# A change to a kernel

A Trainium2 kernel in Tile for eight cores. Each change is traced through the code before it is run; then its result is given, and at the end why.

## The inputs

From the reference program:

~~~python
D_MODEL = 1024
BATCH = 1
SEQ = 1024
DEPTH = 1
MEM_LEN = 256
RMS_EPS = 1e-6
SB_HEADS = 16
SB_HEAD_DIM = 64
SB_WIDTH = SB_HEADS * SB_HEAD_DIM
SB_BLOCK = 128
SSM_EXPAND = 2
SSM_INNER = SSM_EXPAND * D_MODEL
SSM_HEAD_DIM = 64
SSM_HEADS = SSM_INNER // SSM_HEAD_DIM
SSM_GROUPS = 4
SSM_STATE = 128
SSM_CONV = 4
SSM_CHUNK = 128
SSM_CONV_DIM = SSM_INNER + 2 * SSM_GROUPS * SSM_STATE
XA_HEADS = 4
XA_HEAD_DIM = D_MODEL // XA_HEADS
FFN_HIDDEN = ((8 * D_MODEL + 767) // 768) * 256
IN_SIZES = (SB_WIDTH, SB_WIDTH, SB_WIDTH, SSM_INNER, SSM_CONV_DIM, SSM_HEADS, D_MODEL, D_MODEL)
IN_WIDTH = 3 * SB_WIDTH + SSM_INNER + SSM_CONV_DIM + SSM_HEADS + 2 * D_MODEL
kernel_name = "hybrid_stickbreak_ssd_gated_block"
~~~

The reference program's inputs, by name, type and shape, before any split over the cores:

~~~text
x: bfloat16 [1, 1024, 1024]
mem: bfloat16 [1, 256, 1024]
g_pre_mix: bfloat16 [1, 1024]
w_in: bfloat16 [1, 1024, 10272]
conv_w: bfloat16 [1, 4, 3072]
conv_b: bfloat16 [1, 3072]
dt_bias: bfloat16 [1, 32]
a_log: bfloat16 [1, 32]
d_skip: bfloat16 [1, 32]
g_ssm_norm: bfloat16 [1, 2048]
w_br_att: bfloat16 [1, 1024, 1024]
w_br_ssm: bfloat16 [1, 2048, 1024]
w_mix_out: bfloat16 [1, 1024, 1024]
g_post_mix: bfloat16 [1, 1024]
g_pre_xa: bfloat16 [1, 1024]
g_mem: bfloat16 [1, 1024]
w_xq: bfloat16 [1, 1024, 1024]
w_xkv: bfloat16 [1, 1024, 2048]
w_xo: bfloat16 [1, 1024, 1024]
g_post_xa: bfloat16 [1, 1024]
g_pre_ffn: bfloat16 [1, 1024]
w_gu: bfloat16 [1, 1024, 5632]
w_down: bfloat16 [1, 2816, 1024]
g_post_ffn: bfloat16 [1, 1024]
~~~

## The kernel

This version passes the check below.

~~~python
from concourse import mybir
import concourse.bass as bass
from concourse.libnrt import PhysicalAddress
from concourse.replica_groups import get_dma_mask_from_physical, logical_to_physical_core_id
from contextlib import ExitStack
BF = mybir.dt.bfloat16
HF = mybir.dt.float16
F32 = mybir.dt.float32
AF = mybir.ActivationFunctionType
ALU = mybir.AluOpType
AX = mybir.AxisListType
GROUPS = [list(range(8))]
EPS = 1e-6
def input_shard_spec():
    ax = ("core_a", "core_b", "hbm")
    return {"dt_bias": (None, ax), "a_log": (None, ax), "d_skip": (None, ax)}
def kernel(tc, ins, outs):
    nc = tc.nc
    with ExitStack() as es:
        _body(nc, tc, ins, outs, es)
def _body(nc, tc, ins, outs, es):
    A = lambda k: ins[k]
    x_d, mem_d, w_in = A("x"), A("mem"), A("w_in")
    pid = nc.sync.partition_id()
    act, dve, pool_e, pe = nc.scalar, nc.vector, nc.gpsimd, nc.tensor
    cst = es.enter_context(tc.sbuf_pool(name="cst", bufs=1))
    wp = es.enter_context(tc.sbuf_pool(name="wp", bufs=10))
    ps = es.enter_context(tc.psum_pool(name="ps", bufs=1))
    def big(dt=F32, name="big"):
        return ps.tile([128, 1024], dt, name=name, tag="big", bufs=2)
    def mm(dt=F32, name="mm"):
        return ps.tile([128, 512], dt, name=name, tag="mm", bufs=3)
    def wide(name, dt=HF):
        return ps.tile([128, 1024], dt, name=name, tag="mm", bufs=3)
    def wtile(shape, dt=BF, name="w"):
        return wp.tile(shape, dt, name=name, tag="w")
    def kxn(ap2d):
        return ap2d.rearrange("(k p) c -> p k c", p=128)
    def const(shape, dt, name):
        return cst.tile(shape, dt, name=name)
    def after(inst, prior):
        tc.add_manual_dep(inst.ins, prior.ins.name, mybir.DependencyInfo(mybir.DependencyClass.NoSync, mybir.DependencyReason.DATA), reason="order")
    def wait_for(inst, prior):
        tc.add_manual_dep(inst.ins, prior.ins.name, mybir.DependencyInfo(mybir.DependencyClass.Sync, mybir.DependencyReason.DATA), reason="order")
    dma = nc.sync.dma_start
    xh = [wtile([128, 4, 1024], name=f"x{h}") for h in range(2)]
    xsrc = x_d[0].rearrange("(h q p) c -> h p q c", h=2, p=128)
    act.dma_start(out=xh[0][:, 0, :], in_=xsrc[0, :, 0, :])
    dma(out=xh[0][:, 1, :], in_=xsrc[0, :, 1, :])
    dma(out=xh[0][:, 2:4, :], in_=xsrc[0, :, 2:4, :])
    rowa = const([128, 128], BF, "rowa")
    dve.memset(rowa[:], 0.0)
    dma(out=rowa[0:8, :], in_=A("g_pre_mix")[0].rearrange("(r c) -> r c", c=128))
    def row_load(name, src_row, n):
        t = const([128, n], BF, name)
        dma(out=t[:], in_=src_row.to_broadcast([128, n]))
        return t
    def wcols(t, lo, n, off):
        dma(out=t[:, :, lo:lo + n], in_=kxn(w_in[0, :, bass.ds(off, n)]))
    wqk = wtile([128, 8, 256], name="wqk")
    wcols(wqk, 0, 128, pid * 128)
    wcols(wqk, 128, 128, pid * 128 + 1024)
    for q in (0, 2):
        dma(out=xh[1][:, q:q + 2, :], in_=xsrc[1, :, q:q + 2, :])
    alog = row_load("alog", A("a_log")[0:1, :], 4)
    wvz = wtile([128, 8, 388], name="wvz")
    wcols(wvz, 0, 128, pid * 128 + 2048)
    wcols(wvz, 128, 256, pid * 256 + 3072)
    wcols(wvz, 384, 4, pid * 4 + 8192)
    dtb = row_load("dtb", A("dt_bias")[0:1, :], 4)
    dskip = row_load("dskip", A("d_skip")[0:1, :], 4)
    wx = wtile([128, 8, 512], name="wx")
    wcols(wx, 0, 256, pid * 256 + 5120)
    wcols(wx, 256, 128, (pid // 2) * 128 + 7168)
    wcols(wx, 384, 128, (pid // 2) * 128 + 7680)
    onesf = const([128, 128], F32, "onesf")
    pool_e.memset(onesf[:], 1.0)
    ident = const([128, 128], HF, "ident")
    pool_e.affine_select(out=ident[:], in_=onesf[:], pattern=[[-1, 128]], compare_op=ALU.is_equal, fill=0.0, base=0, channel_multiplier=1)
    identb = const([128, 128], BF, "identb")
    pool_e.affine_select(out=identb[:], in_=onesf[:], pattern=[[-1, 128]], compare_op=ALU.is_equal, fill=0.0, base=0, channel_multiplier=1)
    ones = const([128, 128], HF, "ones")
    dve.memset(ones[:], 1.0)
    def keep_busy(n, lhsT):
        for _ in range(n):
            p = ps.tile([128, 512], F32, name="idle", tag="acc", bufs=1)
            pe.matmul(out=p[:], lhsT=lhsT, rhs=ones[:].unsqueeze(1).to_broadcast([128, 4, 128]), start=True, stop=True)
    keep_busy(9, ones[:])
    mhalf = const([128, 8], F32, "mhalf")
    dve.memset(mhalf[:], -0.5)
    warm = const([128, 8], F32, "warm")
    act.activation(out=warm[:], in_=mhalf[:], func=AF.Square)
    triu = const([128, 128], HF, "triu")
    pool_e.affine_select(out=triu[:], in_=onesf[:], pattern=[[1, 128]], compare_op=ALU.is_ge, fill=0.0, base=0, channel_multiplier=-1)
    nones = const([128, 128], HF, "nones")
    dve.memset(nones[:], -1.0)
    ntril = const([128, 128], HF, "ntril")
    pool_e.affine_select(out=ntril[:], in_=nones[:], pattern=[[-1, 128]], compare_op=ALU.is_ge, fill=0.0, base=0, channel_multiplier=1)
    stril = const([128, 128], HF, "stril")
    pool_e.affine_select(out=stril[:], in_=onesf[:], pattern=[[-1, 128]], compare_op=ALU.is_gt, fill=0.0, base=0, channel_multiplier=1)
    cmean = const([128, 2], BF, "cmean")
    dve.memset(cmean[:], 1.0 / 1024)
    cola = const([128, 8], F32, "cola")
    tp = mm(BF, "tprow")
    pe.transpose(out=tp[:, 0:128], in_=rowa[:], identity=identb[:])
    dve.tensor_copy(out=cola[:], in_=tp[:, 0:8])
    kvall = const([128, 8, 512], HF, "kvall")
    gat = const([128, 8, 2, 128], HF, "gat")
    yrecv = const([128, 8, 256], HF, "yrecv")
    orecv = const([128, 8, 128], HF, "orecv")
    def exchange(out_t, in_t, kind):
        with tc.collective(replica_groups=GROUPS, shared_outs=[out_t], sems=1) as cc:
            (recv,) = cc.sems
            kw = {"repeat": "R p f -> S p R f"} if kind == "ag" else {"rearrange": "R p S f -> S p R f"}
            inc = cc.remote_dma_broadcast_einops(out_t, in_t, remote_sem=recv, **kw)
            cc.wait_inc(recv, 16, acquire=[out_t])
    pows = []
    evacs = []
    def rms_pow(pool, mean, n, name, eng=pool_e):
        r = pool.tile([128, n], F32, name=name, tag="rp" + str(n), bufs=4)
        pows.append(eng.tensor_scalar(out=r[:], in0=mean, scalar1=EPS, scalar2=None, op0=ALU.add))
        r2 = pool.tile([128, n], F32, name=name + "p", tag="rq" + str(n), bufs=4)
        pows.append(pool_e.tensor_tensor(out=r2[:], in0=r[:], in1=mhalf[:, 0:n], op=ALU.pow))
        return r2
    mx = ExitStack()
    mp = mx.enter_context(tc.sbuf_pool(name="mix", bufs=1))
    mb = mx.enter_context(tc.sbuf_pool(name="ssd", bufs=1))
    kz = mp.tile([128, 2, 1024], HF, name="kz")
    dve.memset(kz[64:128, 0, :].bitcast(F32), 0.0)
    dve.memset(kz[0:64, 1, :].bitcast(F32), 0.0)
    vz = mp.tile([128, 8, 128], HF, name="vz")
    xraw = mb.tile([128, 4, 1027], HF, name="xraw", tag="xr")
    dve.memset(xraw[:, :, 0:3], 0.0)
    memt = wtile([128, 2, 1024], name="memt")
    hT = [wtile([128, 8, 512], HF, name=f"hT{h}") for h in range(2)]
    def stats(src, nm):
        sq = mp.tile([128, 1024], BF, name=f"sq{nm}", tag="wt", bufs=7)
        ss = mb.tile([128, 1], F32, name=f"ss{nm}", tag="ss", bufs=4)
        act.activation(out=sq[:], in_=src, func=AF.Square, scale=1.0 / 32, accum_out=ss[:])
        return rms_pow(mb, ss[:], 1, f"r{nm}")
    def scale_t(src, r2, nm):
        dr = mb.tile([128, 128], HF, name=f"dr{nm}", tag="dr", bufs=2)
        evacs.append(dve.tensor_scalar(out=dr[:], in0=ident[:], scalar1=r2[:, 0:1], scalar2=None, op0=ALU.mult))
        t = big(F32, "tpx")
        for k in range(8):
            pe.matmul(out=t[:, k * 128:(k + 1) * 128], lhsT=src[:, k * 128:(k + 1) * 128], rhs=dr[:], start=True, stop=True)
        return t
    def evac_t(t, dst, gcols):
        g = gcols.unsqueeze(2).to_broadcast([128, 8, 128])
        evacs.append(dve.tensor_tensor(out=dst, in0=t[:].rearrange("p (k t) -> p k t", k=8), in1=g, op=ALU.mult))
    def norm_transpose(src, nm, dst, gcols):
        evac_t(scale_t(src, stats(src, nm), nm), dst, gcols)
    qT = mp.tile([128, 1024], HF, name="qT")
    zsi = mb.tile([128, 8, 256], HF, name="zsi")
    dtr = mb.tile([128, 8, 4], F32, name="dtr")
    def proj_half(w, lo, j, name):
        p = mm(F32, name)
        for k in range(8):
            pe.matmul(out=p[:], lhsT=w[:, k, lo:lo + 128], rhs=hT[j][:, k, :], start=(k == 0), stop=(k == 7))
        return p
    xsrc_ = lambda n: xh[n // 4][:, n % 4, :]
    xdst_ = lambda n: hT[n // 4][:, :, (n % 4) * 128:(n % 4 + 1) * 128]
    def xtile(n):
        norm_transpose(xsrc_(n), f"x{n}", xdst_(n), cola[:])
    def proj_vz(c):
        j, i = c // 4, c % 4
        p = mm(F32, "pvz")
        for k in range(8):
            pe.matmul(out=p[:, 0:388], lhsT=hT[j][:, k, i * 128:(i + 1) * 128], rhs=wvz[:, k, :], start=(k == 0), stop=(k == 7))
        act.activation(out=vz[:, c, :], in_=p[:, 0:128], func=AF.Copy)
        dve.tensor_tensor(out=dtr[:, c, :], in0=p[:, 384:388], in1=dtb[:], op=ALU.add)
        act.activation(out=zsi[:, c, :], in_=p[:, 128:384], func=AF.Copy)
    xr, xt = {}, {}
    for step, n in (("s", 0), ("s", 1), ("t", 0), ("s", 2), ("t", 1), ("e", 0), ("s", 3), ("t", 2), ("e", 1), ("t", 3), ("e", 2), ("e", 3)):
        if step == "s":
            xr[n] = stats(xsrc_(n), f"x{n}")
        elif step == "t":
            xt[n] = scale_t(xsrc_(n), xr[n], f"x{n}")
        else:
            evac_t(xt[n], xdst_(n), cola[:])
    for seq in (evacs, pows):
        for a, b in zip(seq[:-1], seq[1:]):
            after(b, a)
    dma(out=memt[:], in_=mem_d[0].rearrange("(a p) c -> p a c", p=128))
    memT = wtile([128, 8, 256], HF, name="memT")
    wg = wtile([128, 8, 512], name="wg")
    wcols(wg, 0, 128, pid * 128 + 8224)
    wcols(wg, 128, 128, pid * 128 + 9248)
    rows = const([128, 128], BF, "rows")
    dve.memset(rows[:], 0.0)
    w_rows = {}
    r = 0
    for nm, n in (("g_mem", 8), ("g_pre_xa", 8), ("g_pre_ffn", 8), ("g_ssm_norm", 16), ("g_post_mix", 8), ("g_post_xa", 8)):
        dma(out=rows[r:r + n, :], in_=A(nm)[0].rearrange("(r c) -> r c", c=128))
        w_rows[nm] = r
        r += n
    seg_off = [pid * 256, pid * 256 + 128, 2048 + (pid // 2) * 128, 2560 + (pid // 2) * 128]
    r_cw = r
    for s in range(4):
        dma(out=rows[r:r + 4, :], in_=A("conv_w")[0, :, bass.ds(seg_off[s], 128)])
        r += 4
    r_cb = r
    for s in range(4):
        dma(out=rows[r:r + 1, :], in_=A("conv_b")[0:1, bass.ds(seg_off[s], 128)])
        r += 1
    wxkv = A("w_xkv")
    dma(out=wg[:, :, 256:384], in_=kxn(wxkv[0, :, bass.ds(pid * 128, 128)]))
    dma(out=wg[:, :, 384:512], in_=kxn(wxkv[0, :, bass.ds(pid * 128 + 1024, 128)]))
    xres = const([128, 1024], BF, "xres")
    dma(out=xres[:], in_=x_d[0, bass.ds(pid * 128, 128), :])
    gpf = row_load("gpf", A("g_post_ffn")[0:1, :], 1024)
    for j in range(2):
        sl = slice(j * 512, (j + 1) * 512)
        p = proj_half(wqk, 0, j, "pq")
        act.activation(out=qT[:, sl], in_=p[:], func=AF.Copy, scale=0.125)
        if j == 0:
            xtile(4)
        p = proj_half(wqk, 128, j, "pk")
        act.activation(out=kz[0:64, 0, sl], in_=p[0:64, :], func=AF.Copy)
        act.activation(out=kz[64:128, 1, sl], in_=p[64:128, :], func=AF.Copy)
        if j == 0:
            xtile(5)
        if j == 1:
            cols = const([128, 128], F32, "cols")
            tp = mm(BF, "tprow2")
            pe.transpose(out=tp[:, 0:128], in_=rows[:], identity=identb[:])
            dve.tensor_copy(out=cols[:], in_=tp[:, 0:128])
            gcols = lambda nm: cols[:, w_rows[nm]:w_rows[nm] + 8]
        for i in range(4):
            proj_vz(j * 4 + i)
            if j == 0 and i < 2:
                xtile(6 + i)
            if j == 1 and i in (1, 2):
                norm_transpose(memt[:, i - 1, :], f"m{i - 1}", memT[:, :, (i - 1) * 128:i * 128], gcols("g_mem"))
    na = mb.tile([128, 4], F32, name="na")
    act.activation(out=na[:], in_=alog[:], func=AF.Exp)
    def scores(ch, b, off, out_t, stop):
        for h in range(2):
            pe.matmul(out=out_t[:, h * 512 + off:(h + 1) * 512], lhsT=kz[:, h, b * 128:(b + 1) * 128], rhs=qT[:, ch * 512 + off:(ch + 1) * 512], start=True, stop=stop)
    def view(t, off):
        return t[:].rearrange("p (h t) -> p h t", h=2)[:, :, off:512]
    def diag_mask(ap):
        return pool_e.affine_select(out=ap, in_=ap, pattern=[[0, 2], [1, 128]], compare_op=ALU.is_gt, fill=0.0, base=0, channel_multiplier=-1)
    blocks = [(ch, b, max(0, b - 4 * ch) * 128) for ch in range(2) for b in range(4 * ch + 3, -1, -1)]
    gate = mb.tile([128, 8, 2, 128], HF, name="gate", tag="gate", bufs=1)
    bcT = mb.tile([128, 2, 1024], HF, name="bcT")
    xsT = mb.tile([128, 2, 1024], HF, name="xsT")
    L, convd, dvo, softs = {}, {}, {}, []
    def pass1(ch, b, off):
        t = big(F32, "z1")
        scores(ch, b, off, t, True)
        l = mp.tile([128, 2, 512 - off], BF, name=f"L{ch}_{b}")
        softs.append(act.activation(out=l[:], in_=view(t, off), func=AF.Softplus))
        if b >= 4 * ch:
            diag_mask(l[:, :, 0:128])
        L[ch, b] = l
    def conv_half(s, j, adder=pool_e):
        p = proj_half(wx, s * 128, j, "pxr")
        act.activation(out=xraw[:, s, 3 + j * 512:515 + j * 512], in_=p[:], func=AF.Copy)
        if j == 0:
            return
        tap, ops = [], []
        for k in range(4):
            tk = mp.tile([128, 1024], HF, name=f"tap{k}", tag="wt", bufs=7)
            td = dve.tensor_scalar(out=tk[:], in0=xraw[:, s, k:k + 1024], scalar1=cols[:, r_cw + s * 4 + k:r_cw + s * 4 + k + 1], scalar2=None, op0=ALU.mult)
            tap.append(tk)
            ops.append(td)
        ad = adder.tensor_tensor(out=tap[0][:], in0=tap[0][:], in1=tap[1][:], op=ALU.add)
        if adder is dve:
            ops.append(ad)
        ops.append(dve.tensor_tensor(out=tap[2][:], in0=tap[2][:], in1=tap[3][:], op=ALU.add))
        cv = mp.tile([128, 1024], HF, name=f"cv{s}", tag="wt", bufs=7)
        ops.append(dve.tensor_tensor(out=cv[:], in0=tap[0][:], in1=tap[2][:], op=ALU.add))
        convd[s] = cv
        dvo[s] = ops
    def conv_act(s):
        dst = bcT[:, s - 2, :] if s >= 2 else xsT[:, s, :]
        return act.activation(out=dst, in_=convd[s][:], func=AF.Silu, bias=cols[:, r_cb + s:r_cb + s + 1])
    for i, (s, j) in enumerate([(2, 0), (2, 1), (3, 0), (3, 1), (0, 0), (0, 1)]):
        pass1(*blocks[2 * i])
        pass1(*blocks[2 * i + 1])
        conv_half(s, j, dve if s == 0 else pool_e)
    dt = mb.tile([128, 8, 4], F32, name="dt")
    last_sp = act.activation(out=dt[:], in_=dtr[:], func=AF.Softplus)
    for si in softs:
        after(last_sp, si)
    conv_half(1, 0)
    conv_half(1, 1)
    silus = [conv_act(2), conv_act(3), conv_act(0)]
    for q in range(2):
        silus.append(act.activation(out=zsi[:, q * 4:(q + 1) * 4, :], in_=zsi[:, q * 4:(q + 1) * 4, :], func=AF.Silu))
    silus.append(conv_act(1))
    for si in silus:
        after(si, last_sp)
    def chain(seq):
        for a, b in zip(seq[:-1], seq[1:]):
            after(b, a)
    adt = mb.tile([128, 32], HF, name="adt")
    a3 = adt[:].rearrange("p (c h) -> p c h", c=8)
    dvq = [dve.scalar_tensor_tensor(out=a3, in0=dt[:], scalar=-1.0, in1=na[:].unsqueeze(1).to_broadcast([128, 8, 4]), op0=ALU.mult, op1=ALU.mult)]
    adtm = [mb.tile([128, 8, 128], HF, name=f"adtm{q}") for q in range(4)]
    def fill_adtm(eng, q):
        return eng.tensor_tensor(out=adtm[q][:], in0=stril[:].unsqueeze(1).to_broadcast([128, 8, 128]), in1=adt[:, q * 8:(q + 1) * 8].unsqueeze(2).to_broadcast([128, 8, 128]), op=ALU.mult)
    fill_adtm(pool_e, 2)
    fill_adtm(pool_e, 3)
    dvq.append(fill_adtm(dve, 0))
    dvq += dvo[0]
    cbm = mb.tile([128, 8, 128], HF, name="cbm")
    peq = []
    for q in range(2):
        pc = mm(F32, "pc")
        for i in range(4):
            c = q * 4 + i
            peq.append(pe.matmul(out=pc[:, i * 128:(i + 1) * 128], lhsT=bcT[:, 0, c * 128:(c + 1) * 128], rhs=bcT[:, 1, c * 128:(c + 1) * 128], start=True, stop=True))
        dvq.append(dve.tensor_tensor(out=cbm[:, q * 4:(q + 1) * 4, :], in0=pc[:].rearrange("p (c t) -> p c t", c=4), in1=triu[:].unsqueeze(1).to_broadcast([128, 4, 128]), op=ALU.mult))
    kvm = mb.tile([128, 512], HF, name="kvm")
    p = mm(F32, "pkv")
    for k in range(8):
        peq.append(pe.matmul(out=p[:, 0:256], lhsT=wg[:, k, 256:384], rhs=memT[:, k, :], start=(k == 0), stop=(k == 7)))
    dvq.append(dve.tensor_copy(out=kvm[:, 0:256], in_=p[:, 0:256]))
    p = mm(F32, "pvm")
    for i in range(2):
        for k in range(8):
            peq.append(pe.matmul(out=p[:, i * 128:(i + 1) * 128], lhsT=memT[:, k, i * 128:(i + 1) * 128], rhs=wg[:, k, 384:512], start=(k == 0), stop=(k == 7)))
    dvq.append(dve.tensor_copy(out=kvm[:, 256:512], in_=p[:, 0:256]))
    exchange(kvall[:], kvm[:], "ag")
    dvq += dvo[1]
    btok = mb.tile([128, 8, 128], HF, name="btok")
    t = wide("tb")
    for c in range(8):
        peq.append(pe.transpose(out=t[:, c * 128:(c + 1) * 128], in_=bcT[:, 0, c * 128:(c + 1) * 128], identity=ident[:]))
    dvq.append(dve.tensor_copy(out=btok[:], in_=t[:].rearrange("p (c f) -> p c f", c=8)))
    dcol = const([128, 2], F32, "dcol")
    for h in range(2):
        after(pool_e.tensor_copy(out=dcol[h * 64:(h + 1) * 64, :], in_=dskip[h * 64:(h + 1) * 64, h:4:2]), pows[-1])
    dgD = mb.tile([128, 2, 128], HF, name="dgD")
    for s in range(2):
        after(dve.tensor_scalar(out=dgD[:, s, :], in0=ident[:], scalar1=dcol[:, s:s + 1], scalar2=None, op0=ALU.mult), evacs[-1])
    pac = mm(F32, "pac")
    peq.append(pe.matmul(out=pac[:, 0:32], lhsT=triu[:], rhs=adt[:], start=True, stop=True))
    peq.append(pe.matmul(out=pac[:, 32:64], lhsT=ones[:], rhs=adt[:], start=True, stop=True))
    ex = mb.tile([128, 96], F32, name="ex")
    dvq.append(dve.tensor_copy(out=ex[:, 0:64], in_=pac[:, 0:64]))
    dvq.append(dve.tensor_tensor(out=ex[:, 64:96], in0=ex[:, 32:64], in1=ex[:, 0:32], op=ALU.subtract))
    expi = act.activation(out=ex[:], in_=ex[:], func=AF.Exp)
    for si in silus:
        after(expi, si)
    eac = lambda c: ex[:, c * 4:c * 4 + 4]
    edc = lambda c: ex[:, 32 + c * 4:36 + c * 4]
    dte = ex[:, 64:96]
    b4 = lambda ap: ap.unsqueeze(2).to_broadcast([128, 4, 64])
    v4 = lambda ap: ap.rearrange("p (h f) -> p h f", h=4)
    xdw = mb.tile([128, 2, 8, 256], HF, name="xdw", tag="xr")
    for s in range(2):
        t = wide("txs")
        for c in range(8):
            peq.append(pe.transpose(out=t[:, c * 128:(c + 1) * 128], in_=xsT[:, s, c * 128:(c + 1) * 128], identity=ident[:]))
        dtq = dt[:, :, 2 * s:2 * s + 2].unsqueeze(3).to_broadcast([128, 8, 2, 64])
        dvq.append(dve.tensor_tensor(out=xdw[:, 0, :, s * 128:(s + 1) * 128].rearrange("p c (h f) -> p c h f", h=2), in0=t[:].rearrange("p (c h f) -> p c h f", c=8, h=2), in1=dtq, op=ALU.mult))
    dvq.append(fill_adtm(dve, 1))
    chain(dvq)
    chain(peq[:-8])
    for c in range(7):
        pool_e.tensor_tensor(out=v4(xdw[:, 1, c, :]), in0=v4(xdw[:, 0, c, :]), in1=b4(dte[:, c * 4:c * 4 + 4]), op=ALU.mult)
    xT = const([128, 8, 128], HF, "xT")
    def residual_t():
        t = wide("tpx", BF)
        for k in range(8):
            pe.transpose(out=t[:, k * 128:(k + 1) * 128], in_=xres[:, k * 128:(k + 1) * 128], identity=identb[:])
        dve.tensor_copy(out=xT[:], in_=t[:].rearrange("p (k t) -> p k t", k=8))
    y = mb.tile([128, 8, 256], HF, name="y")
    prevs = [None]
    def decay(c):
        pd = mm(F32, "pd")
        for h in range(4):
            pe.matmul(out=pd[:, h * 128:(h + 1) * 128], lhsT=adtm[c // 2][:, c % 2 * 4 + h, :], rhs=triu[:], start=True, stop=True)
        dk = mb.tile([128, 4, 128], HF, name="dk", tag="dk", bufs=2)
        di = act.activation(out=dk[:], in_=pd[:].rearrange("p (h t) -> p h t", h=4), func=AF.Exp)
        after(di, expi)
        M = mb.tile([128, 4, 128], HF, name="M", tag="M", bufs=2)
        dve.tensor_tensor(out=M[:], in0=dk[:], in1=cbm[:, c, :].unsqueeze(1).to_broadcast([128, 4, 128]), op=ALU.mult)
        return M
    def chunk(c, M):
        po = mm(F32, "po")
        for s in range(2):
            pe.matmul(out=po[:, s * 128:(s + 1) * 128], lhsT=xsT[:, s, c * 128:(c + 1) * 128], rhs=dgD[:, s, :], start=True, stop=False)
            for h in (2 * s, 2 * s + 1):
                pe.matmul(out=po[:, h * 64:(h + 1) * 64], lhsT=M[:, h, :], rhs=xdw[:, 0, c, h * 64:(h + 1) * 64], start=False, stop=(h == 2 * s + 1))
        if c > 0:
            pe.matmul(out=po[:, 256:512], lhsT=bcT[:, 1, c * 128:(c + 1) * 128], rhs=prevs[0][:], start=True, stop=True)
            yo = mb.tile([128, 256], HF, name="yo", tag="yo", bufs=2)
            dve.tensor_tensor(out=v4(yo[:]), in0=v4(po[:, 256:512]), in1=b4(eac(c)), op=ALU.mult)
            yt = mb.tile([128, 256], HF, name="yt", tag="yt", bufs=2)
            dve.tensor_tensor(out=yt[:], in0=yo[:], in1=po[:, 0:256], op=ALU.add)
            dve.tensor_tensor(out=y[:, c, :], in0=yt[:], in1=zsi[:, c, :], op=ALU.mult)
        else:
            dve.tensor_tensor(out=y[:, c, :], in0=po[:, 0:256], in1=zsi[:, c, :], op=ALU.mult)
        if c < 7:
            pst = mm(F32, "pst")
            pe.matmul(out=pst[:, 0:256], lhsT=btok[:, c, :], rhs=xdw[:, 1, c, :], start=True, stop=True)
            nprev = mb.tile([128, 256], HF, name="prevh", tag="prevh", bufs=2)
            if c == 0:
                dve.tensor_copy(out=nprev[:], in_=pst[:, 0:256])
            else:
                dp = mb.tile([128, 256], HF, name="dp", tag="dp", bufs=2)
                pool_e.tensor_tensor(out=v4(dp[:]), in0=v4(prevs[0][:]), in1=b4(edc(c)), op=ALU.mult)
                dve.tensor_tensor(out=nprev[:], in0=dp[:], in1=pst[:, 0:256], op=ALU.add)
            prevs[0] = nprev
    oT = mp.tile([128, 8, 128], HF, name="oT")
    st = {}
    def flush(keep, top):
        acc = st["acc"]
        while len(st["pend"]) > keep:
            bb, oo, ww = st["pend"].pop(0)
            for tb in range(oo // 128, 4):
                for h in range(2):
                    st["done"] += 1
                    lo = tb * 128 + h * 64
                    mi = pe.matmul(out=acc[:, lo:lo + 64], lhsT=ww[:, h, tb * 128:(tb + 1) * 128], rhs=vz[:, bb, h * 64:(h + 1) * 64], start=(st["done"] == 1), stop=(st["done"] == 8 * top - 4))
                    if "tpy" in st:
                        after(mi, st["tpy"])
    def sums0():
        t = mb.tile([128, 2, 1024], BF, name="S0", tag="gate", bufs=1)
        s1, s0 = t[:, :, 0:256], t[:, :, 256:640]
        l3, l2, l1 = (L[0, b][:] for b in (3, 2, 1))
        dve.tensor_copy(out=s1[:, :, 0:128], in_=l2[:, :, 0:128])
        dve.tensor_tensor(out=s1[:, :, 128:256], in0=l2[:, :, 128:256], in1=l3, op=ALU.add)
        dve.tensor_copy(out=s0[:, :, 0:128], in_=l1[:, :, 0:128])
        dve.tensor_tensor(out=s0[:, :, 128:384], in0=l1[:, :, 128:384], in1=s1, op=ALU.add)
        st["S0"] = {3: None, 2: l3, 1: s1, 0: s0}
    def block2(ch, b, off):
        top = 4 * ch + 3
        if b == top:
            st["S"] = mp.tile([128, 2, 512], BF, name="S", tag="S", bufs=1) if ch else None
            st["acc"] = ps.tile([128, 512], F32, name="oacc", tag="acc", bufs=1)
            st["done"], st["pend"] = 0, []
        S, acc = st["S"], st["acc"]
        soff = off + 128 if b >= 4 * ch else 0
        t = big(F32, "z2")
        l = L[ch, b]
        scores(ch, b, off, t, False)
        for h in range(2):
            lo = h * 512
            last = soff >= 512
            pe.matmul(out=t[:, lo + off:lo + 512], lhsT=ntril[:], rhs=l[:, h, :], start=False, stop=last)
            if not last:
                st["last"] = pe.matmul(out=t[:, lo + soff:lo + 512], lhsT=nones[:], rhs=S[:, h, soff:512] if ch else st["S0"][b][:, h, :], start=False, stop=True)
        w = mp.tile([128, 2, 512], HF, name="w", tag="wt", bufs=7)
        after(act.activation(out=w[:, :, off:512], in_=view(t, off), func=AF.Exp), expi)
        if b >= 4 * ch:
            st["mask"] = diag_mask(w[:, :, off:off + 128])
            if (ch, b) == (0, 3):
                after(st["rg"], st["mask"])
        if b > 0 and ch:
            if b >= 4 * ch:
                dve.tensor_copy(out=S[:, :, off:off + 128], in_=l[:, :, 0:128])
                if off + 128 < 512:
                    dve.tensor_tensor(out=S[:, :, off + 128:512], in0=S[:, :, off + 128:512], in1=l[:, :, 128:], op=ALU.add)
            else:
                dve.tensor_tensor(out=S[:], in0=S[:], in1=l[:], op=ALU.add)
        st["pend"].append((b, off, w))
        if b == 0 and ch == 0:
            group_t()
        if b != top:
            flush(0 if b == 0 else 2, top)
        if b == 0:
            ot = mp.tile([128, 4, 128], HF, name="ot", tag="ot", bufs=1)
            act.copy(out=ot[:], in_=acc[:].rearrange("p (s t) -> p s t", s=4))
            t = mm(HF, "tpo")
            for tb in range(4):
                pe.transpose(out=t[:, tb * 128:(tb + 1) * 128], in_=ot[:, tb, :], identity=ident[:])
            dve.tensor_copy(out=oT[:, ch * 4:(ch + 1) * 4, :], in_=t[:].rearrange("p (s t) -> p s t", s=4))
    ynT = wtile([128, 16, 128], HF, name="ynT")
    yg = yrecv[:].rearrange("p r f -> p (r f)")
    rgs = []
    def group_stats():
        for half in range(2):
            ssg = mb.tile([128, 2], F32, name=f"ssg{half}")
            for g in range(2):
                src = yg[:, (half * 2 + g) * 512:(half * 2 + g + 1) * 512]
                jk = mp.tile([128, 512], BF, name="jk", tag="wt", bufs=7)
                if half == 0 and g == 0:
                    act.activation(out=jk[:], in_=src, func=AF.Square, scale=512 ** -0.5, accum_out=ssg[:, g:g + 1])
                else:
                    dve.scalar_tensor_tensor(out=jk[:], in0=src, scalar=1.0 / 512, in1=src, op0=ALU.mult, op1=ALU.mult, accum_out=ssg[:, g:g + 1])
            rgs.append(rms_pow(mb, ssg[:], 2, f"rg{half}"))
            st["stats"] = pows[-2]
            st.setdefault("rg", pows[-2])
        for g in range(4):
            gs_ = yg[:, g * 512:(g + 1) * 512]
            dve.tensor_scalar(out=gs_, in0=gs_, scalar1=rgs[g // 2][:, g % 2:g % 2 + 1], scalar2=None, op0=ALU.mult)
    def group_t():
        for g in range(4):
            t = mm(HF, "tpy")
            for k in range(4):
                st["tpy"] = pe.transpose(out=t[:, k * 128:(k + 1) * 128], in_=yg[:, (g * 4 + k) * 128:(g * 4 + k + 1) * 128], identity=ident[:])
                after(st["tpy"], st["last"])
            c0 = w_rows["g_ssm_norm"] + g * 4
            if g == 3:
                for k in range(4):
                    act.activation(out=ynT[:, g * 4 + k, :], in_=t[:, k * 128:(k + 1) * 128], func=AF.Copy, scale=cols[:, c0 + k:c0 + k + 1])
            else:
                gb = cols[:, c0:c0 + 4].unsqueeze(2).to_broadcast([128, 4, 128])
                dve.tensor_tensor(out=ynT[:, g * 4:(g + 1) * 4, :], in0=t[:].rearrange("p (k t) -> p k t", k=4), in1=gb, op=ALU.mult)
    def gate_half(g, j):
        p = proj_half(wg, g * 128, j, "pg")
        ti = act.activation(out=gate[:, j * 4:(j + 1) * 4, g, :], in_=p[:].rearrange("p (s t) -> p s t", s=4), func=AF.Tanh, scale=0.5)
        after(ti, expi)
    gates = [(g, j) for g in range(2) for j in range(2)]
    order = [blk for blk in blocks if blk[0] == 1] + [blk for blk in blocks if blk[0] == 0]
    Ms = {0: decay(0)}
    nb = 0
    for step in "BCBGCCBGCBCGBTGXSCBCCYBBNBBBB":
        if step == "B":
            block2(*order[nb])
            nb += 1
        elif step == "C":
            c = len(Ms) - 1
            if c < 7:
                Ms[c + 1] = decay(c + 1)
            else:
                Ms[8] = None
            chunk(c, Ms[c])
        elif step == "G":
            gate_half(*gates.pop(0))
        elif step == "T":
            residual_t()
        elif step == "X":
            exchange(gat[:].rearrange("p r g t -> p r (g t)"), gate[:].rearrange("p s g t -> p s (g t)"), "a2a")
        elif step == "Y":
            exchange(yrecv[:], y[:], "a2a")
        elif step == "N":
            group_stats()
        else:
            sums0()
    exchange(orecv[:], oT[:], "a2a")
    mx.close()
    tp_ = es.enter_context(tc.sbuf_pool(name="tok", bufs=1, reuse_waits="tile"))
    wq = es.enter_context(tc.sbuf_pool(name="wq", bufs=4, reuse_waits="tile"))
    loads = []
    def wload(name, src, k0, nk, c0, ncols, second=False):
        t = wq.tile([128, nk, ncols], BF, name=name, tag="wq") if second else wtile([128, nk, ncols], name=name)
        d = dma(out=t[:], in_=kxn(src[0, k0 * 128:(k0 + nk) * 128, c0:c0 + ncols]))
        if loads:
            after(d, loads[-1])
        loads.append(d)
        return t
    wss = [wload(f"wss{i}", A("w_br_ssm"), i * 4, 4, 0, 1024) for i in range(4)]
    wat = [wload(f"wat{i}", A("w_br_att"), i * 4, 4, 0, 1024) for i in range(2)]
    wmx = [wload(f"wmx{i}", A("w_mix_out"), i * 4, 4, 0, 1024) for i in range(2)]
    wxq = [wload(f"wxq{i}", A("w_xq"), i * 4, 4, 0, 1024, i == 1) for i in range(2)]
    wait_for(loads[-1], st["stats"])
    wxo = [wload(f"wxo{i}", A("w_xo"), i * 4, 4, 0, 1024, True) for i in range(2)]
    pe_last = [None]
    junk = tp_.tile([128, 512], BF, name="junk")
    def mm_cm(out_t, w_of, rhs_of, ks, m0, nm, nk):
        for m in range(nm):
            for k in ks:
                pe_last[0] = pe.matmul(out=out_t[:, m * 128:(m + 1) * 128], lhsT=w_of(k, m0 + m), rhs=rhs_of(k), start=(k == 0), stop=(k == nk - 1))
    def mm_split(w_of, rhs_of, name, alt=False):
        ts = [(big if alt else mm)(F32, name + str(h))[:, 0:512] for h in range(2)]
        for k0 in (0, 4):
            for h in range(2):
                for m in range(4):
                    for k in range(k0, k0 + 4):
                        pe.matmul(out=ts[h][:, m * 128:(m + 1) * 128], lhsT=w_of(k, h * 4 + m), rhs=rhs_of(k), start=(k == 0 and m == 0), stop=(k == 7 and m == 3))
        return ts
    wsel = lambda w: (lambda k, m: w[k // 4][:, k % 4, m * 128:(m + 1) * 128])
    gview = lambda g, h: gat[:, h * 4:(h + 1) * 4, g, :]
    v44 = lambda ap: ap.rearrange("p (m t) -> p m t", m=4)
    ms = [tp_.tile([128, 4, 128], F32, name=f"ms{h}") for h in range(2)]
    mgT = [tp_.tile([128, 4, 128], HF, name=f"mgT{h}") for h in range(2)]
    for h in range(2):
        t = mm(F32, "pbs")
        mm_cm(t, wsel(wss), lambda k: ynT[:, k, :], range(16), h * 4, 4, 16)
        if h == 0:
            wait_for(loads[-1], pe_last[0])
        gate_op = dve.scalar_tensor_tensor(out=ms[h][:], in0=gview(1, h), scalar=1.0, in1=v44(t[:]), op0=ALU.add, op1=ALU.mult)
    for h in range(2):
        t = mm(F32, "pba")
        mm_cm(t, wsel(wat), lambda k: orecv[:, k, :], range(8), h * 4, 4, 8)
        ta = tp_.tile([128, 4, 128], F32, name="ta", tag="ta", bufs=2)
        dve.scalar_tensor_tensor(out=ta[:], in0=gview(0, h), scalar=1.0, in1=v44(t[:]), op0=ALU.add, op1=ALU.mult)
        dve.tensor_tensor(out=mgT[h][:], in0=ta[:], in1=ms[h][:], op=ALU.add)
    def token_factor(sq, name):
        p = mm(F32, name)
        for k in range(8):
            pe.matmul(out=p[:, 0:1], lhsT=sq[k // 4][:, k % 4, :], rhs=cmean[:, 0:1], start=(k == 0), stop=(k == 7))
        return rms_pow(tp_, p[:, 0:1], 1, name, dve)
    def row_of(rr, name, prior=None):
        d = tp_.tile([128, 128], HF, name=name + "d", tag="dgr", bufs=2)
        dve.tensor_scalar(out=d[:], in0=ident[:], scalar1=rr[:, 0:1], scalar2=None, op0=ALU.mult)
        p = mm(F32, name)
        pi = pe.matmul(out=p[:, 0:128], lhsT=ones[:], rhs=d[:], start=True, stop=True)
        if prior is not None:
            after(pi, prior)
        rb = tp_.tile([128, 128], HF, name=name + "b", tag="rb", bufs=2)
        dve.tensor_copy(out=rb[:], in_=p[:, 0:128])
        return rb
    bc4 = lambda ap: ap.unsqueeze(2).to_broadcast([128, 4, 128])
    def post_norm(ts, base, g_post, g_pre, name, half=1.0):
        halves = lambda dt_, nm: [tp_.tile([128, 4, 128], dt_, name=f"{name}{nm}{h}", tag=f"{nm}{h}", bufs=2) for h in range(2)]
        u, sq, xn, hx, sq2 = halves(HF, "u"), halves(BF, "q"), halves(HF, "n"), halves(HF, "h"), halves(BF, "p")
        ops = []
        for h in range(2):
            act.activation(out=sq[h][:], in_=v44(ts[h]), func=AF.Square, scale=half)
            if h == 0:
                dve.scalar_tensor_tensor(out=u[0][:], in0=v44(ts[0]), scalar=half, in1=bc4(gcols(g_post)[:, 0:4]), op0=ALU.mult, op1=ALU.mult)
        tf = token_factor(sq, name + "f")
        after(dve.scalar_tensor_tensor(out=u[1][:], in0=v44(ts[1]), scalar=half, in1=bc4(gcols(g_post)[:, 4:8]), op0=ALU.mult, op1=ALU.mult), pows[-2])
        keep_busy(3, sq[1][:, 3, :])
        rb = row_of(tf, name + "r")
        keep_busy(2, rb[:])
        for h in range(2):
            ops.append(dve.tensor_tensor(out=u[h][:], in0=u[h][:], in1=rb[:].unsqueeze(1).to_broadcast([128, 4, 128]), op=ALU.mult))
            ops.append(dve.tensor_tensor(out=xn[h][:], in0=u[h][:], in1=base[h], op=ALU.add))
            for k in range(4):
                g = gcols(g_pre)[:, h * 4 + k:h * 4 + k + 1]
                if k == 3:
                    act.activation(out=hx[h][:, k, :], in_=xn[h][:, k, :], func=AF.Copy, scale=g)
                else:
                    ops.append(dve.tensor_scalar(out=hx[h][:, k, :], in0=xn[h][:, k, :], scalar1=g, scalar2=None, op0=ALU.mult))
        for a, b in zip(ops[:-1], ops[1:]):
            after(b, a)
        for h in range(2):
            act.activation(out=sq2[h][:], in_=xn[h][:], func=AF.Square)
        return [t_[:] for t_ in xn], hx, sq2
    ts = mm_split(wsel(wmx), lambda k: mgT[k // 4][:, k % 4, :], "pmix")
    x1, h2, sq2 = post_norm(ts, [xT[:, 0:4, :], xT[:, 4:8, :]], "g_post_mix", "g_pre_xa", "x1", 0.5)
    r2 = token_factor(sq2, "f2")
    ts = mm_split(wsel(wxq), lambda k: h2[k // 4][:, k % 4, :], "pxq", True)
    r2s = tp_.tile([128, 1], F32, name="r2s")
    r2n = tp_.tile([128, 1], F32, name="r2n")
    dve.tensor_scalar(out=r2n[:], in0=r2[:, 0:1], scalar1=-1.0 / 16, scalar2=None, op0=ALU.mult)
    dve.tensor_scalar(out=r2s[:], in0=r2[:, 0:1], scalar1=1.0 / 16, scalar2=None, op0=ALU.mult)
    xqT = [tp_.tile([128, 4, 128], HF, name=f"xqT{h}") for h in range(2)]
    act.activation(out=xqT[0][:], in_=v44(ts[0]), func=AF.Copy)
    act.activation(out=xqT[1][:], in_=v44(ts[1]), func=AF.Copy)
    pT = [tp_.tile([128, 2, 128], HF, name=f"pT{h}") for h in range(4)]
    xoT = [tp_.tile([128, 4, 128], HF, name=f"xoT{h}") for h in range(2)]
    scs, pexs, dens = [], [], []
    for h in range(4):
        if h < 2:
            sc = big(F32, "psc")
        else:
            sc = mm(F32, "psc") if h == 2 else ps.tile([128, 512], F32, name="psc", tag="acc", bufs=1)
        for j in range(2):
            pe.matmul(out=sc[:, 0:256], lhsT=xqT[h // 2][:, (2 * h + j) % 4, :], rhs=kvall[:, 2 * h + j, 0:256], start=(j == 0), stop=(j == 1))
        scs.append(sc)
    def soft_a(h):
        mxc = tp_.tile([128, 1], F32, name=f"mxc{h}")
        nmx = tp_.tile([128, 1], F32, name=f"nmx{h}")
        den = tp_.tile([128, 1], F32, name=f"den{h}")
        pex = tp_.tile([128, 256], HF, name=f"pex{h}")
        dve.tensor_reduce(out=mxc[:], in_=scs[h][:, 0:256], axis=AX.X, op=ALU.max)
        dve.tensor_scalar(out=nmx[:], in0=mxc[:], scalar1=r2n[:, 0:1], scalar2=None, op0=ALU.mult)
        act.activation(out=pex[:], in_=scs[h][:, 0:256], func=AF.Exp, scale=r2s[:, 0:1], bias=nmx[:], accum_out=den[:])
        pexs.append(pex)
        dens.append(den)
    def soft_b(h):
        rdn = tp_.tile([128, 1], F32, name=f"rdn{h}")
        dve.reciprocal(out=rdn[:], in_=dens[h][:])
        dve.tensor_scalar(out=pexs[h][:], in0=pexs[h][:], scalar1=rdn[:, 0:1], scalar2=None, op0=ALU.mult)
        t = mm(HF, "tpp")
        for j in range(2):
            pe.transpose(out=t[:, j * 128:(j + 1) * 128], in_=pexs[h][:, j * 128:(j + 1) * 128], identity=ident[:])
        (dve.tensor_copy if h == 3 else act.copy)(out=pT[h][:], in_=t[:, 0:256].rearrange("p (j t) -> p j t", j=2))
    def values(hb):
        t = mm(F32, "pxo")
        for m in range(4):
            R = hb * 4 + m
            for j in range(2):
                pe.matmul(out=t[:, m * 128:(m + 1) * 128], lhsT=kvall[:, R, 256 + j * 128:384 + j * 128], rhs=pT[R // 2][:, j, :], start=(j == 0), stop=(j == 1))
        act.activation(out=xoT[hb][:], in_=v44(t[:]), func=AF.Copy)
    for h in range(5):
        if h < 4:
            soft_a(h)
        if h > 0:
            soft_b(h - 1)
        if h == 2:
            values(0)
    values(1)
    ts = mm_split(wsel(wxo), lambda k: xoT[k // 4][:, k % 4, :], "pxo2")
    x2, h3, sq3 = post_norm(ts, x1, "g_post_xa", "g_pre_ffn", "x2")
    actT = tp_.tile([128, 22, 128], HF, name="actT")
    rb3 = None
    for i in range(6):
        nb = 4 if i < 5 else 2
        wgate = wload(f"wgt{i}", A("w_gu"), 0, 8, i * 512, nb * 128, i == 0)
        wup = wload(f"wup{i}", A("w_gu"), 0, 8, 2816 + i * 512, nb * 128)
        tg = mm(F32, "pg2")
        mm_cm(tg, lambda k, m: wgate[:, k, m * 128:(m + 1) * 128], lambda k: h3[k // 4][:, k % 4, :], range(8), 0, nb, 8)
        if rb3 is None:
            r3 = token_factor(sq3, "f3")
        tu = mm(F32, "pu2")
        mm_cm(tu, lambda k, m: wup[:, k, m * 128:(m + 1) * 128], lambda k: h3[k // 4][:, k % 4, :], range(8), 0, nb, 8)
        if rb3 is None:
            rb3 = row_of(r3, "r3", pe_last[0])
        rbb = rb3[:].unsqueeze(1).to_broadcast([128, nb, 128])
        vn = lambda ap: ap.rearrange("p (m t) -> p m t", m=nb)
        gs = tp_.tile([128, nb, 128], F32, name="gs", tag="gs", bufs=2)
        dve.tensor_tensor(out=gs[:], in0=vn(tg[:, 0:nb * 128]), in1=rbb, op=ALU.mult)
        sg = tp_.tile([128, nb, 128], HF, name="sg", tag="sg", bufs=2)
        act.activation(out=sg[:], in_=gs[:], func=AF.Silu)
        us = tp_.tile([128, nb, 128], HF, name="us", tag="us", bufs=2)
        dve.tensor_tensor(out=us[:], in0=vn(tu[:, 0:nb * 128]), in1=rbb, op=ALU.mult)
        dve.tensor_tensor(out=actT[:, i * 4:i * 4 + nb, :], in0=us[:], in1=sg[:], op=ALU.mult)
    last_gu = pe_last[0]
    fin = [wtile([128, 8, 512], name=f"fin{j}") for j in range(2)]
    for f in fin:
        pool_e.memset(f[:], 0.0)
    x2t = tp_.tile([128, 1024], HF, name="x2t")
    t = big(HF, "tx2")
    for k in range(8):
        after(pe.transpose(out=t[:, k * 128:(k + 1) * 128], in_=x2[k // 4][:, k % 4, :], identity=ident[:]), last_gu)
    act.activation(out=x2t[:], in_=t[:], func=AF.Copy)
    wdn = [wload(f"wdn{i}", A("w_down"), i * 4, 4 if i < 5 else 2, 0, 1024, i < 4) for i in range(6)]
    tgd = tp_.tile([128, 1024], F32, name="tgd")
    ssd = [tp_.tile([128, 1], F32, name=f"ssd{i}") for i in range(5)]
    for j, (a, b) in enumerate(((0, 512), (512, 768), (768, 1024))):
        t = mm(F32, "pdn")[:, 0:b - a]
        for k in range(22):
            pe.matmul(out=t, lhsT=actT[:, k, :], rhs=wdn[k // 4][:, k % 4, a:b], start=(k == 0), stop=(k == 21))
        act.activation(out=junk[:, 0:b - a], in_=t, func=AF.Square, scale=1.0 / 32, accum_out=ssd[j][:])
        if j == 1:
            dve.tensor_tensor(out=ssd[3][:], in0=ssd[0][:], in1=ssd[1][:], op=ALU.add)
        if j == 2:
            tot = dve.tensor_tensor(out=ssd[4][:], in0=ssd[2][:], in1=ssd[3][:], op=ALU.add)
            rr = rms_pow(tp_, ssd[4][:], 1, "rfin")
        tg_ = dve.tensor_tensor(out=tgd[:, a:b], in0=t, in1=gpf[:, a:b], op=ALU.mult)
        if j == 2:
            after(tg_, tot)
    o = tp_.tile([128, 1024], BF, name="xout")
    for j in range(2):
        js = slice(j * 512, (j + 1) * 512)
        dve.scalar_tensor_tensor(out=o[:, js], in0=tgd[:, js], scalar=rr[:, 0:1], in1=x2t[:, js], op0=ALU.mult, op1=ALU.add)
    with tc.collective(replica_groups=GROUPS, shared_outs=[f[:] for f in fin], sems=2) as cc:
        for arm in tc.SwitchCoreId([mybir.EngineType.Pool]):
            rank = arm.logical % 8
            phys = lambda r: logical_to_physical_core_id(arm.logical - rank + r, arm.node_id_4) % 128
            mask = lambda a, b: get_dma_mask_from_physical(a, b)
            to = PhysicalAddress.from_phys(phys(0), node_id=arm.node_id_4)
            for j in range(2):
                cc.remote_dma(fin[j][:, rank, :], o[:, j * 512:(j + 1) * 512], remote_sem=cc.sems[j], pid=to.pnc, routing_id=to.rid, dma_engine_mask=mask(phys(rank), phys(0)))
            if rank == 0:
                for j in range(2):
                    cc.wait_inc(cc.sems[j], sum(mask(phys(r), phys(0)).bit_count() for r in range(8)), acquire=[fin[j][:]])
    for j in range(2):
        dma(out=outs[0][0, :, j * 512:(j + 1) * 512].rearrange("(r p) f -> p r f", p=128), in_=fin[j][:])
~~~

## The check

Each version is built for the chip and then run in the instruction-level simulator with its race detector on. The run must end, and the outputs must be finite and agree with the reference within bounds. A version can fail by a data race, a semaphore race, a deadlock, NaN or inf, wrong values, a read of memory that it has not written, or a refusal by the build. The simulator fills memory that was never written with NaN and refuses most reads of bytes that still belong to an earlier tile. Tile gives a tile its slot at its first write; tiles of one tag take their slots in the order in which the code first writes them, while other ready work may be reordered; a deadlock over slots is found when the kernel is built.

## Change 1, to the kernel above

~~~diff
--- before.py
+++ after.py
@@ -256,10 +256,15 @@
         L[ch, b] = l
     def conv_half(s, j, adder=pool_e):
         p = proj_half(wx, s * 128, j, "pxr")
-        act.activation(out=xraw[:, s, 3 + j * 512:515 + j * 512], in_=p[:], func=AF.Copy)
+        dst = xraw[:, s, 3 + j * 512:515 + j * 512]
+        first = []
+        if (s, j) == (0, 1):
+            first.append(dve.tensor_copy(out=dst, in_=p[:]))
+        else:
+            act.activation(out=dst, in_=p[:], func=AF.Copy)
         if j == 0:
             return
-        tap, ops = [], []
+        tap, ops = [], first
         for k in range(4):
             tk = mp.tile([128, 1024], HF, name=f"tap{k}", tag="wt", bufs=7)
             td = dve.tensor_scalar(out=tk[:], in0=xraw[:, s, k:k + 1024], scalar1=cols[:, r_cw + s * 4 + k:r_cw + s * 4 + k + 1], scalar2=None, op0=ALU.mult)
@@ -285,7 +290,7 @@
     for si in softs:
         after(last_sp, si)
     conv_half(1, 0)
-    conv_half(1, 1)
+    conv_half(1, 1, dve)
     silus = [conv_act(2), conv_act(3), conv_act(0)]
     for q in range(2):
         silus.append(act.activation(out=zsi[:, q * 4:(q + 1) * 4, :], in_=zsi[:, q * 4:(q + 1) * 4, :], func=AF.Silu))
@@ -301,35 +306,34 @@
     adtm = [mb.tile([128, 8, 128], HF, name=f"adtm{q}") for q in range(4)]
     def fill_adtm(eng, q):
         return eng.tensor_tensor(out=adtm[q][:], in0=stril[:].unsqueeze(1).to_broadcast([128, 8, 128]), in1=adt[:, q * 8:(q + 1) * 8].unsqueeze(2).to_broadcast([128, 8, 128]), op=ALU.mult)
-    fill_adtm(pool_e, 2)
-    fill_adtm(pool_e, 3)
-    dvq.append(fill_adtm(dve, 0))
+    for q in range(4):
+        fill_adtm(pool_e, q)
     dvq += dvo[0]
     cbm = mb.tile([128, 8, 128], HF, name="cbm")
-    peq = []
+    peq, late = [], []
     for q in range(2):
         pc = mm(F32, "pc")
         for i in range(4):
             c = q * 4 + i
             peq.append(pe.matmul(out=pc[:, i * 128:(i + 1) * 128], lhsT=bcT[:, 0, c * 128:(c + 1) * 128], rhs=bcT[:, 1, c * 128:(c + 1) * 128], start=True, stop=True))
-        dvq.append(dve.tensor_tensor(out=cbm[:, q * 4:(q + 1) * 4, :], in0=pc[:].rearrange("p (c t) -> p c t", c=4), in1=triu[:].unsqueeze(1).to_broadcast([128, 4, 128]), op=ALU.mult))
+        (dvq if q == 0 else late).append(dve.tensor_tensor(out=cbm[:, q * 4:(q + 1) * 4, :], in0=pc[:].rearrange("p (c t) -> p c t", c=4), in1=triu[:].unsqueeze(1).to_broadcast([128, 4, 128]), op=ALU.mult))
     kvm = mb.tile([128, 512], HF, name="kvm")
     p = mm(F32, "pkv")
     for k in range(8):
         peq.append(pe.matmul(out=p[:, 0:256], lhsT=wg[:, k, 256:384], rhs=memT[:, k, :], start=(k == 0), stop=(k == 7)))
-    dvq.append(dve.tensor_copy(out=kvm[:, 0:256], in_=p[:, 0:256]))
+    late.append(dve.tensor_copy(out=kvm[:, 0:256], in_=p[:, 0:256]))
     p = mm(F32, "pvm")
     for i in range(2):
         for k in range(8):
             peq.append(pe.matmul(out=p[:, i * 128:(i + 1) * 128], lhsT=memT[:, k, i * 128:(i + 1) * 128], rhs=wg[:, k, 384:512], start=(k == 0), stop=(k == 7)))
-    dvq.append(dve.tensor_copy(out=kvm[:, 256:512], in_=p[:, 0:256]))
+    late.append(dve.tensor_copy(out=kvm[:, 256:512], in_=p[:, 0:256]))
     exchange(kvall[:], kvm[:], "ag")
     dvq += dvo[1]
     btok = mb.tile([128, 8, 128], HF, name="btok")
     t = wide("tb")
     for c in range(8):
         peq.append(pe.transpose(out=t[:, c * 128:(c + 1) * 128], in_=bcT[:, 0, c * 128:(c + 1) * 128], identity=ident[:]))
-    dvq.append(dve.tensor_copy(out=btok[:], in_=t[:].rearrange("p (c f) -> p c f", c=8)))
+    late.append(dve.tensor_copy(out=btok[:], in_=t[:].rearrange("p (c f) -> p c f", c=8)))
     dcol = const([128, 2], F32, "dcol")
     for h in range(2):
         after(pool_e.tensor_copy(out=dcol[h * 64:(h + 1) * 64, :], in_=dskip[h * 64:(h + 1) * 64, h:4:2]), pows[-1])
@@ -342,6 +346,7 @@
     ex = mb.tile([128, 96], F32, name="ex")
     dvq.append(dve.tensor_copy(out=ex[:, 0:64], in_=pac[:, 0:64]))
     dvq.append(dve.tensor_tensor(out=ex[:, 64:96], in0=ex[:, 32:64], in1=ex[:, 0:32], op=ALU.subtract))
+    dvq += late
     expi = act.activation(out=ex[:], in_=ex[:], func=AF.Exp)
     for si in silus:
         after(expi, si)
@@ -357,7 +362,6 @@
             peq.append(pe.transpose(out=t[:, c * 128:(c + 1) * 128], in_=xsT[:, s, c * 128:(c + 1) * 128], identity=ident[:]))
         dtq = dt[:, :, 2 * s:2 * s + 2].unsqueeze(3).to_broadcast([128, 8, 2, 64])
         dvq.append(dve.tensor_tensor(out=xdw[:, 0, :, s * 128:(s + 1) * 128].rearrange("p c (h f) -> p c h f", h=2), in0=t[:].rearrange("p (c h f) -> p c h f", c=8, h=2), in1=dtq, op=ALU.mult))
-    dvq.append(fill_adtm(dve, 1))
     chain(dvq)
     chain(peq[:-8])
     for c in range(7):
@@ -406,6 +410,8 @@
                 pool_e.tensor_tensor(out=v4(dp[:]), in0=v4(prevs[0][:]), in1=b4(edc(c)), op=ALU.mult)
                 dve.tensor_tensor(out=nprev[:], in0=dp[:], in1=pst[:, 0:256], op=ALU.add)
             prevs[0] = nprev
+    yn_s = wtile([128, 4096], HF, name="yn_s")
+    ynT = yn_s[:, 0:2048].rearrange("p (k t) -> p k t", k=16)
     oT = mp.tile([128, 8, 128], HF, name="oT")
     st = {}
     def flush(keep, top):
@@ -420,7 +426,7 @@
                     if "tpy" in st:
                         after(mi, st["tpy"])
     def sums0():
-        t = mb.tile([128, 2, 1024], BF, name="S0", tag="gate", bufs=1)
+        t = yn_s[:, 2048:3328].bitcast(BF).rearrange("p (h t) -> p h t", h=2)
         s1, s0 = t[:, :, 0:256], t[:, :, 256:640]
         l3, l2, l1 = (L[0, b][:] for b in (3, 2, 1))
         dve.tensor_copy(out=s1[:, :, 0:128], in_=l2[:, :, 0:128])
@@ -470,7 +476,6 @@
             for tb in range(4):
                 pe.transpose(out=t[:, tb * 128:(tb + 1) * 128], in_=ot[:, tb, :], identity=ident[:])
             dve.tensor_copy(out=oT[:, ch * 4:(ch + 1) * 4, :], in_=t[:].rearrange("p (s t) -> p s t", s=4))
-    ynT = wtile([128, 16, 128], HF, name="ynT")
     yg = yrecv[:].rearrange("p r f -> p (r f)")
     rgs = []
     def group_stats():
@@ -510,7 +515,7 @@
     order = [blk for blk in blocks if blk[0] == 1] + [blk for blk in blocks if blk[0] == 0]
     Ms = {0: decay(0)}
     nb = 0
-    for step in "BCBGCCBGCBCGBTGXSCBCCYBBNBBBB":
+    for step in "BCBGCBCCBCBCBSBCCYTGBGGXNBBBB":
         if step == "B":
             block2(*order[nb])
             nb += 1
@@ -549,14 +554,14 @@
     wat = [wload(f"wat{i}", A("w_br_att"), i * 4, 4, 0, 1024) for i in range(2)]
     wmx = [wload(f"wmx{i}", A("w_mix_out"), i * 4, 4, 0, 1024) for i in range(2)]
     wxq = [wload(f"wxq{i}", A("w_xq"), i * 4, 4, 0, 1024, i == 1) for i in range(2)]
-    wait_for(loads[-1], st["stats"])
     wxo = [wload(f"wxo{i}", A("w_xo"), i * 4, 4, 0, 1024, True) for i in range(2)]
-    pe_last = [None]
+    pe_last, pe_hist = [None], []
     junk = tp_.tile([128, 512], BF, name="junk")
     def mm_cm(out_t, w_of, rhs_of, ks, m0, nm, nk):
         for m in range(nm):
             for k in ks:
-                pe_last[0] = pe.matmul(out=out_t[:, m * 128:(m + 1) * 128], lhsT=w_of(k, m0 + m), rhs=rhs_of(k), start=(k == 0), stop=(k == nk - 1))
+                pe_hist.append(pe.matmul(out=out_t[:, m * 128:(m + 1) * 128], lhsT=w_of(k, m0 + m), rhs=rhs_of(k), start=(k == 0), stop=(k == nk - 1)))
+        pe_last[0] = pe_hist[-1]
     def mm_split(w_of, rhs_of, name, alt=False):
         ts = [(big if alt else mm)(F32, name + str(h))[:, 0:512] for h in range(2)]
         for k0 in (0, 4):
@@ -574,7 +579,7 @@
         t = mm(F32, "pbs")
         mm_cm(t, wsel(wss), lambda k: ynT[:, k, :], range(16), h * 4, 4, 16)
         if h == 0:
-            wait_for(loads[-1], pe_last[0])
+            wait_for(loads[6], pe_hist[23])
         gate_op = dve.scalar_tensor_tensor(out=ms[h][:], in0=gview(1, h), scalar=1.0, in1=v44(t[:]), op0=ALU.add, op1=ALU.mult)
     for h in range(2):
         t = mm(F32, "pba")
~~~

### Trace

1. The hunks, in order.
 - `conv_half`: for (s, j) = (0, 1) the copy of `pxr` (PSUM, tag "mm") into `xraw` moves from act to dve and heads `ops`.
 - `conv_half(1, 1, dve)`: the tap0+tap1 add for s=1 moves to dve and joins `dvo[1]`.
 - All four `fill_adtm` calls run on pool_e; two leave `dvq`.
 - A list `late` takes the second `cbm` multiply, both `kvm` copies and the `btok` copy; `dvq += late` stands after the two `ex` operations.
 - `yn_s`, [128, 4096] HF in tag "w", holds `ynT` in columns 0:2048 and the S0 sums in 2048:3328. S0 leaves tag "gate".
 - The step string is reordered.
 - `wait_for(loads[-1], st["stats"])` goes; the other wait becomes `wait_for(loads[6], pe_hist[23])`; `mm_cm` fills `pe_hist`.

2. Copy of `pxr` on dve: is it legal, and is it ordered? VectorE may read fp32 PSUM and write fp16 SBUF. It is the first entry of `dvo[0]`, so `dvq` places it after the `adt` product, which needs `dt`, hence `last_sp`, which follows every Softplus of pass1. Those use tag "big" (2 slots) and wait for no later "mm" tile. Meanwhile `pxr`(0,1) holds one "mm" slot, and `conv_half(1,0)` and `(1,1)` can use the other two, drained by act. The taps read `xraw` after this write through the tracked dependency. No cycle here.

3. Tag "wt", 7 slots: do the s=1 taps fit? `cv2`, `cv3` and `cv0` live until their Silus, and 3 + 4 taps = 7. `cv1` needs an eighth, which comes when tap1 is released after `ad`, or when a Silu finishes. `ad` precedes `cv1`'s write in `ops`. The Silus wait only for `last_sp` and their inputs. Closed.

4. `fill_adtm` on pool_e: its operands `stril`, `adt` and `adtm[q]` are all SBUF, legal for GpSimd, and `adt` is written by the head of `dvq`. `decay(0)` reads `adtm[0]` after the tracked write.

5. `late`: which PSUM slots do the delayed readers hold? Tiles of tag "mm" (`bufs=3`; `wide` uses the same tag) in first-write order across this part are pc(q=0), pc(q=1), pkv, pvm, tb, pac, txs(0), txs(1).
 The new `dvq` is: adt; dvo[0]; cbm(q=0); dvo[1]; `ex[:, 0:64]` copy; `ex[:, 64:96]` subtract; cbm(q=1); kvm[0:256]; kvm[256:512]; btok; xdw s=0; xdw s=1. `chain(dvq)` puts an edge between every neighbouring pair.
 `peq` has 4 + 4 + 8 + 16 + 8 + 2 + 16 = 58 entries, so `chain(peq[:-8])` covers the first 50: pc, pc, pkv, pvm, tb, pac and the first txs tile.

6. The slots by hand, with every earlier tile drained.
 - pc(0) takes slot A, pc(1) slot B, pkv slot C.
 - pvm, the fourth tile, needs a release. cbm(q=0) reads pc(0) and stands early in `dvq`; it needs only dvo[0] and pc(0). A frees and pvm takes it.
 - tb, the fifth, needs another release. Now A = pvm, B = pc(1), C = pkv.
 - B's reader is cbm(q=1), C's is `kvm[:, 0:256]`, A's is `kvm[:, 256:512]`. All three are in `late`.

7. Can any of those three run before tb is written? The first `late` entry has an edge from the subtract into `ex[:, 64:96]`, which follows `dve.tensor_copy(out=ex[:, 0:64], in_=pac[:, 0:64])`. That copy needs the two pac matmuls. Both stand in `peq` after the eight tb transposes, inside the chained part, and pac is also first written after tb in the tag's order. The loop is: tb transpose 0 → a slot of B, C or A → cbm(q=1) or a kvm copy → ex subtract → ex copy → pac matmul → tb transpose 7 → tb transpose 0.

8. Could a different release open it? Slot A went to pvm, and no tile of this tag can be written between pvm and tb. If an earlier tile such as a `pxr` still held a slot, there would be fewer free, not more. The edges from `after` are NoSync, but they fix the order within dve and within pe, and the scheduler must respect them while it allocates. In the code before the change each reader stood in `dvq` before the pac copy (cbm(q=1), both kvm, btok, then ex), so tb could take pc(1)'s slot. The move of those four readers behind `ex` closes the loop whatever the timing.

9. `yn_s`: tag "w" has 10 slots, 8192 B being the size of the largest tiles, and 4096 × 2 B = 8192 B. Ten tiles stand before it (x0, x1, wqk, wvz, wx, memt, hT0, hT1, memT, wg); x0 has finished its use long before `sums0` writes. Columns 2048:3328 are 1280, which is 2 × 640; `s1` takes 0:256 and `s0` 256:640. The widths match `l2` (256) and `l1` (384). `ynT` ends at 2048, so there is no overlap. Both parts are written before they are read.

10. The step string has 12 B, 8 C, 4 G, and one each of T, X, S, Y and N. Y (position 17) follows the eighth C; X follows the fourth G; S precedes block (0,3); N precedes the last four B, so `st["rg"]` exists when block (0,3) uses it. That edge delays only the pool add, not the `jk` tiles. Closed.

11. Loads: indices 0-3 are wss, 4-5 wat, 6-7 wmx. `wmx0` waits for matmul 23 of the 64 in pbs h=0, which needs only `wss` and `ynT`. Those loads precede index 6, so no loop arises. The removed wait on `st["stats"]` only delayed a load.

12. Weighing: steps 5 to 8 give a cycle over the three "mm" slots that holds on every schedule and is met while the build allocates slots, before any simulated value exists. The other places closed. The forecast is a deadlock found at build, with tb waiting for a slot that only the `late` operations can free.

Verdict before the run: it deadlocks (chance of passing: 3 in 100).

### Result

The version deadlocked.

~~~text
concourse.bass_interp.DeadlockException: Deadlock detected!
Tile tb_824 (needed by I-825, InstMatmult from kernel.py::335) is waiting for a slot of tag 'mm' of pool 'ps' (bufs=3); all of that tag's slots are held by pc_783, pkv_790, pvm_800.
Tile z2_970 (needed by I-971, InstMatmult from kernel.py::239) is waiting for a slot of tag 'big' of pool 'ps' (bufs=2); all of that tag's slots are held by z2_890, z2_920.
If the tiles on a line above must be live at the same time, raise bufs= for their tag or give some of them another tag.
Core 0, ins I-788, InstTensorTensor from kernel.py::319 deadlocked waiting for instruction I-845, InstTensorTensor from kernel.py::348 to start in instruction I-788
Core 0, ins I-799, InstTensorCopy from kernel.py::324 deadlocked waiting for instruction I-788, InstTensorTensor from kernel.py::319 to start in instruction I-799
Core 0, ins I-817, InstTensorCopy from kernel.py::329 deadlocked waiting for instruction I-799, InstTensorCopy from kernel.py::324 to start in instruction I-817
Core 0, ins I-821, InstRemoteDMABroadcastHostgenTriggerAnt from kernel.py::115 deadlocked waiting for instruction I-817, InstTensorCopy from kernel.py::329 to complete in instruction I-821
Core 0, ins I-821, InstRemoteDMABroadcastHostgenTriggerAnt from kernel.py::115 deadlocked waiting for instruction I-799, InstTensorCopy from kernel.py::324 to complete in instruction I-821
Core 0, ins I-822, InstRemoteWaitInc from kernel.py::116 deadlocked waiting for instruction I-821, InstRemoteDMABroadcastHostgenTriggerAnt from kernel.py::115 to complete in instruction I-822
Core 0, ins I-826, InstMatmult from kernel.py::335 deadlocked waiting for instruction I-825, InstMatmult from kernel.py::335 to start in instruction I-826
Core 0, ins I-827, InstMatmult from kernel.py::335 deadlocked waiting for instruction I-825, InstMatmult from kernel.py::335 to start in instruction I-827
Core 0, ins I-828, InstMatmult from kernels/tile_
~~~

## Trying a fix

Steps 5 to 8 found it: tb_824 is refused a slot while pc_783, pkv_790 and pvm_800 hold all three, and I-788 waits for the subtract I-845. The pac matmuls must precede pvm, in slot A once cbm(q=0) frees it; the late readers can stay behind ex.

~~~diff
--- before.py
+++ after.py
@@ -323,4 +323,7 @@
         peq.append(pe.matmul(out=p[:, 0:256], lhsT=wg[:, k, 256:384], rhs=memT[:, k, :], start=(k == 0), stop=(k == 7)))
     late.append(dve.tensor_copy(out=kvm[:, 0:256], in_=p[:, 0:256]))
+    pac = mm(F32, "pac")
+    peq.append(pe.matmul(out=pac[:, 0:32], lhsT=triu[:], rhs=adt[:], start=True, stop=True))
+    peq.append(pe.matmul(out=pac[:, 32:64], lhsT=ones[:], rhs=adt[:], start=True, stop=True))
     p = mm(F32, "pvm")
     for i in range(2):
@@ -341,7 +344,4 @@
     for s in range(2):
         after(dve.tensor_scalar(out=dgD[:, s, :], in0=ident[:], scalar1=dcol[:, s:s + 1], scalar2=None, op0=ALU.mult), evacs[-1])
-    pac = mm(F32, "pac")
-    peq.append(pe.matmul(out=pac[:, 0:32], lhsT=triu[:], rhs=adt[:], start=True, stop=True))
-    peq.append(pe.matmul(out=pac[:, 32:64], lhsT=ones[:], rhs=adt[:], start=True, stop=True))
     ex = mb.tile([128, 96], F32, name="ex")
     dvq.append(dve.tensor_copy(out=ex[:, 0:64], in_=pac[:, 0:64]))
~~~

Slot A goes from pc(0) to pac, and the ex copy frees it for pvm. Then cbm(q=1) frees B for tb, the first kvm copy C for txs(0), the second A for txs(1). The chained part of peq still has 50 entries. The z2 line should go too, since its Exp waits for expi. No space is added. The remaining risk is a second fault in the reordered steps or yn_s, which the build had not reached. Chance of passing: 84 in 100.

The patched version passed the check.

The run confirms that the build now gets past the slots, and that `yn_s`, the step string and the load waits pass the check behind them; the patched version was not run on a chip. The patch cures the fault. "must precede pvm" holds only while `pac` stays in tag "mm": by the code, tag "acc" with `pac` between `pvm` and `tb` would do too. The printed patch gives up `pvm`'s independence of the `ex` copy.

## Why change 1 failed

The deciding rule, that a tag's tiles are first written in code order, is a stated rule of Tile. An edge that only fixes the order within one engine counts as well, because slots are given out under that order.

The original kernel had the same late `pac`, but its readers of `pc`, `pkv`, `pvm` and `tb` stood before the `ex` copy in `dvq`, which protected it. The `z2` line was a consequence: each `z2` is freed by an Exp ordered after `expi`, which needs `ex`.

On a chip. The build stops while the instructions are being ordered, so no program exists and nothing reaches a chip.

The trace in hindsight. Steps 5 to 8 decided it, and their holders and edge are those of the message. The counts 58 and 50 hold on recount.

In step 10, "Y (position 17)" counts from zero, as step 11 does with matmul 23; counted from one, Y is the 18th character. It follows the eighth C, as the step says.

The result settles the doubt of step 8, whether another release could open the loop. It names no fault in `yn_s`, the step string or the load waits, and the patched version keeps all three.

To carry over. When readers of PSUM tiles are moved later in an ordered chain, list the tag's tiles in first-write order. Check that no reader needed to free a slot now waits for a result whose own matmuls are ordered behind the tile that needs that slot.
